# Scheduling of the second PE warm-up burst between the first modulation step and the first projection chunks

A Trainium2 kernel in Tile, reviewed for correctness before it was run.

## The reference

~~~python
import math
import jax, jax.numpy as jnp
from jax import lax
import numpy as np
D_MODEL = 2048
BATCH = 1
SEQ = 256
DEPTH = 1
DEC_BATCH = 8
DEC_SEQ = 1
PAST_LEN = 2048
PAGE_SIZE = 128
RET_HEADS = 8
RET_QK_DIM = D_MODEL // RET_HEADS
RET_V_DIM = 2 * RET_QK_DIM
D_RET_QK = RET_HEADS * RET_QK_DIM
D_RET_V = RET_HEADS * RET_V_DIM
RET_CHUNK = 128
ROPE_BASE = 10000.0
POOL_WINDOWS = (2, 4, 8, 16)
POOL_GROUPS = 4
D_POOL = D_MODEL
POOL_GROUP_DIM = D_POOL // POOL_GROUPS
POOL_STATE = 15
D_FF = 5632
CONV_W = 3
N_MOD = 6
EPS = 1e-6
GN_EPS = 1e-5
IN_SIZES = (D_RET_QK, D_RET_QK, D_RET_V, D_RET_V, D_POOL, D_MODEL, D_MODEL)
D_IN = D_RET_QK * 2 + D_RET_V * 2 + D_POOL + 2 * D_MODEL
kernel_name = 'retention_pool_convffn_hybrid_step'
def _rmsnorm(x, g):
    xf = x.astype(jnp.float32)
    y = xf * lax.rsqrt(jnp.mean(xf * xf, axis=-1, keepdims=True) + EPS)
    return (y * g.astype(jnp.float32)).astype(x.dtype)
def _rotary(x, pos):
    half = x.shape[-1] // 2
    inv = ROPE_BASE ** (-jnp.arange(half, dtype=jnp.float32) / half)
    ang = pos.astype(jnp.float32)[:, None] * inv[None, :]
    cos, sin = jnp.cos(ang), jnp.sin(ang)
    x1, x2 = x[..., :half], x[..., half:]
    return jnp.concatenate([x1 * cos - x2 * sin, x2 * cos + x1 * sin], axis=-1)
def _retention_chunk(S, q, k, v, log_g):
    L = q.shape[2]
    idx = jnp.arange(L, dtype=jnp.float32)
    diff = idx[:, None] - idx[None, :]
    decay = jnp.where(diff >= 0, jnp.exp(jnp.maximum(diff, 0.0)[None] * log_g[:, None, None]), 0.0)
    scores = jnp.einsum('bhld,bhmd->bhlm', q, k) * decay[None]
    q_dec = q * jnp.exp((idx[None, :] + 1.0) * log_g[:, None])[None, :, :, None]
    o = jnp.einsum('bhlm,bhmv->bhlv', scores, v) + jnp.einsum('bhld,bhdv->bhlv', q_dec, S)
    k_dec = k * jnp.exp((L - 1.0 - idx[None, :]) * log_g[:, None])[None, :, :, None]
    S_new = jnp.exp(L * log_g)[None, :, None, None] * S + jnp.einsum('bhmd,bhmv->bhdv', k_dec, v)
    return S_new, o
def _retention(q, k, v, S0):
    B, H, T, _ = q.shape
    chunk = RET_CHUNK if T % RET_CHUNK == 0 else T
    nc = T // chunk
    log_g = jnp.log(1.0 - 2.0 ** (-5.0 - jnp.arange(H, dtype=jnp.float32)))
    def blocks(a):
        return jnp.moveaxis(a.reshape(B, H, nc, chunk, a.shape[-1]), 2, 0)
    def step(S, blk):
        qc, kc, vc = blk
        return _retention_chunk(S, qc, kc, vc, log_g)
    S_fin, o = lax.scan(step, S0, (blocks(q), blocks(k), blocks(v)))
    o = jnp.moveaxis(o, 0, 2).reshape(B, H, T, v.shape[-1])
    return o, S_fin
def _group_norm_heads(o, g):
    mu = jnp.mean(o, axis=-1, keepdims=True)
    var = jnp.mean(jnp.square(o - mu), axis=-1, keepdims=True)
    y = (o - mu) * lax.rsqrt(var + GN_EPS)
    B, H, T, DV = o.shape
    return y.transpose(0, 2, 1, 3).reshape(B, T, H * DV) * g.astype(jnp.float32)
def _pool_mix(u_ext, pos0, T):
    P = POOL_STATE
    uf = u_ext.astype(jnp.float32)
    B = uf.shape[0]
    cs = jnp.concatenate([jnp.zeros((B, 1, D_POOL), jnp.float32), jnp.cumsum(uf, axis=1)], axis=1)
    t = jnp.arange(T, dtype=jnp.int32)
    outs = []
    for gi, w in enumerate(POOL_WINDOWS):
        sl = slice(gi * POOL_GROUP_DIM, (gi + 1) * POOL_GROUP_DIM)
        s = cs[:, P + 1:P + 1 + T, sl] - cs[:, P + 1 - w:P + 1 - w + T, sl]
        cnt = jnp.minimum(pos0 + t + 1, w).astype(jnp.float32)
        outs.append(s / cnt[None, :, None])
    return jnp.concatenate(outs, axis=-1) - uf[:, P:]
def _layer(x, c, pos0, S_ret, pool_prefix, conv_prefix, norm1_g, w_mod, b_mod, w_in, gn_g,
           w_proj_a, w_pool_grp, pool_scale, w_proj_b, w_out, norm2_g, w_up, conv_w, conv_b, w_down):
    B, T, _ = x.shape
    dt = x.dtype
    mod = (jax.nn.silu(c) @ w_mod + b_mod).reshape(B, N_MOD, D_MODEL)
    shift1, scale1, gate1, shift2, scale2, gate2 = [mod[:, i][:, None, :] for i in range(N_MOD)]
    h = _rmsnorm(x, norm1_g) * (1.0 + scale1) + shift1
    z = h @ w_in
    q, k, v, gr, u, ga, gb = jnp.split(z, [int(s) for s in np.cumsum(IN_SIZES)[:-1]], axis=-1)
    pos = pos0 + jnp.arange(T, dtype=jnp.int32)
    q = _rotary(q.astype(jnp.float32).reshape(B, T, RET_HEADS, RET_QK_DIM).transpose(0, 2, 1, 3), pos)
    k = _rotary(k.astype(jnp.float32).reshape(B, T, RET_HEADS, RET_QK_DIM).transpose(0, 2, 1, 3), pos)
    k = k * (RET_QK_DIM ** -0.5)
    v = v.astype(jnp.float32).reshape(B, T, RET_HEADS, RET_V_DIM).transpose(0, 2, 1, 3)
    o, S_new = _retention(q, k, v, S_ret.astype(jnp.float32))
    y_a = (_group_norm_heads(o, gn_g).astype(dt) * jax.nn.silu(gr)) @ w_proj_a
    u_ext = jnp.concatenate([pool_prefix.astype(dt), u], axis=1)
    p = _pool_mix(u_ext, pos0, T).astype(dt)
    p = jnp.einsum('btgc,gcd->btgd', p.reshape(B, T, POOL_GROUPS, POOL_GROUP_DIM), w_pool_grp)
    y_b = (p.reshape(B, T, D_POOL) * pool_scale) @ w_proj_b
    mixed = jax.nn.sigmoid(ga) * y_a + jax.nn.sigmoid(gb) * y_b
    x = x + gate1 * (mixed @ w_out)
    h2 = _rmsnorm(x, norm2_g) * (1.0 + scale2) + shift2
    up = h2 @ w_up
    ext = jnp.concatenate([conv_prefix.astype(dt), up], axis=1)
    conv = conv_b + sum(ext[:, j:j + T] * conv_w[j] for j in range(CONV_W))
    a, bg = jnp.split(conv, 2, axis=-1)
    x = x + gate2 * ((jax.nn.silu(a) * bg) @ w_down)
    return x, S_new, u_ext[:, -POOL_STATE:], ext[:, -(CONV_W - 1):]
def setup_inputs(seed: int = 0) -> dict:
    key = jax.random.key(seed)
    ks = jax.random.split(key, 24)
    f32 = jnp.float32
    nrm = lambda k, s, sc: jax.random.normal(k, s, f32) * sc
    L = DEPTH
    return {
        'x_prompt': nrm(ks[0], (BATCH, SEQ, D_MODEL), 1.0),
        'x_sample': nrm(ks[1], (DEC_BATCH, DEC_SEQ, D_MODEL), 1.0),
        'c_prompt': nrm(ks[2], (BATCH, D_MODEL), 1.0),
        'c_sample': nrm(ks[3], (DEC_BATCH, D_MODEL), 1.0),
        'state_ret': nrm(ks[4], (L, DEC_BATCH, RET_HEADS, RET_QK_DIM, RET_V_DIM), 1.0),
        'state_pool': nrm(ks[5], (L, DEC_BATCH, POOL_STATE, D_POOL), 1.0),
        'state_conv': nrm(ks[6], (L, DEC_BATCH, CONV_W - 1, 2 * D_FF), 1.0),
        'norm1_g': 1.0 + nrm(ks[7], (L, D_MODEL), 0.02),
        'w_mod': nrm(ks[8], (L, D_MODEL, N_MOD * D_MODEL), 0.1 * D_MODEL ** -0.5),
        'b_mod': nrm(ks[9], (L, N_MOD * D_MODEL), 0.1),
        'w_in': nrm(ks[10], (L, D_MODEL, D_IN), D_MODEL ** -0.5),
        'gn_g': 1.0 + nrm(ks[11], (L, D_RET_V), 0.02),
        'w_proj_a': nrm(ks[12], (L, D_RET_V, D_MODEL), D_RET_V ** -0.5),
        'w_pool_grp': nrm(ks[13], (L, POOL_GROUPS, POOL_GROUP_DIM, POOL_GROUP_DIM), POOL_GROUP_DIM ** -0.5),
        'pool_scale': 1.0 + nrm(ks[14], (L, D_POOL), 0.1),
        'w_proj_b': nrm(ks[15], (L, D_POOL, D_MODEL), D_POOL ** -0.5),
        'w_out': nrm(ks[16], (L, D_MODEL, D_MODEL), D_MODEL ** -0.5),
        'norm2_g': 1.0 + nrm(ks[17], (L, D_MODEL), 0.02),
        'w_up': nrm(ks[18], (L, D_MODEL, 2 * D_FF), D_MODEL ** -0.5),
        'conv_w': nrm(ks[19], (L, CONV_W, 2 * D_FF), CONV_W ** -0.5),
        'conv_b': nrm(ks[20], (L, 2 * D_FF), 0.02),
        'w_down': nrm(ks[21], (L, D_FF, D_MODEL), D_FF ** -0.5),
        'norm_f_g': 1.0 + nrm(ks[22], (D_MODEL,), 0.02),
    }
def reference(x_prompt, x_sample, c_prompt, c_sample, state_ret, state_pool, state_conv,
              norm1_g, w_mod, b_mod, w_in, gn_g, w_proj_a, w_pool_grp, pool_scale, w_proj_b,
              w_out, norm2_g, w_up, conv_w, conv_b, w_down, norm_f_g):
    xp, xs = x_prompt, x_sample
    rp, rs, pp, ps, cp, cs = [], [], [], [], [], []
    for l in range(DEPTH):
        lw = (norm1_g[l], w_mod[l], b_mod[l], w_in[l], gn_g[l], w_proj_a[l], w_pool_grp[l],
              pool_scale[l], w_proj_b[l], w_out[l], norm2_g[l], w_up[l], conv_w[l], conv_b[l], w_down[l])
        S0 = jnp.zeros((BATCH, RET_HEADS, RET_QK_DIM, RET_V_DIM), jnp.float32)
        pool0 = jnp.zeros((BATCH, POOL_STATE, D_POOL), xp.dtype)
        conv0 = jnp.zeros((BATCH, CONV_W - 1, 2 * D_FF), xp.dtype)
        xp, s_r, s_p, s_c = _layer(xp, c_prompt, 0, S0, pool0, conv0, *lw)
        rp.append(s_r.astype(xp.dtype)); pp.append(s_p); cp.append(s_c)
        xs, s_r, s_p, s_c = _layer(xs, c_sample, PAST_LEN, state_ret[l], state_pool[l], state_conv[l], *lw)
        rs.append(s_r.astype(state_ret.dtype)); ps.append(s_p.astype(state_pool.dtype)); cs.append(s_c.astype(state_conv.dtype))
    y_prompt = _rmsnorm(xp, norm_f_g)
    y_sample = _rmsnorm(xs, norm_f_g)
    return (y_prompt, y_sample, jnp.stack(rp), jnp.stack(rs), jnp.stack(pp), jnp.stack(ps), jnp.stack(cp), jnp.stack(cs))
_drawn_inputs = setup_inputs
def setup_inputs(seed=0):
    import zlib
    import numpy as np
    out = dict(_drawn_inputs(seed))
    spreads = {}
    factors = {'gn_g': 64.0, 'pool_scale': 8.0, 'norm2_g': 8.093, 'conv_b': 8.0, 'norm_f_g': 8.01}
    for name, (base, spread) in spreads.items():
        noise = np.random.default_rng([zlib.crc32(name.encode()), seed]).standard_normal(out[name].shape)
        drawn = base * np.exp(spread * noise) if base else spread * noise
        out[name] = __import__('jax').numpy.asarray(drawn.astype(out[name].dtype))
    for name, factor in factors.items():
        out[name] = (out[name] * factor).astype(out[name].dtype)
    return out
~~~

## The kernel before

This version passed the check below.

Parts that the change does not touch are left out, as marked.

~~~python
from contextlib import ExitStack
import numpy as np
import concourse.bacc as bacc
import concourse.bass as bass
import concourse.tile as tile
from concourse import mybir
from concourse.bass_utils import run_bass_kernel_spmd
F32 = mybir.dt.float32
F32R = mybir.dt.float32r
AF = mybir.ActivationFunctionType
ALU = mybir.AluOpType
PSUM = bass.MemoryType.PSUM
P = 128
D = 2048
KT = D // P
TP = 256
NS = 8
T = TP + NS
H = 8
DQK = 256
DV = 512
PAST = 2048
DFF = 5632
FB = DFF // P
FG = 4
EPS = 1e-6
GN_EPS = 1e-5
WINDOWS = (2, 4, 8, 16)
G_Q, G_K, G_V, G_GR, G_U, G_GA, G_GB = 0, 8, 16, 32, 48, 56, 64
V_G1, V_G2, V_GF, V_GN, V_PS, V_CB, V_CW, V_BM = 0, 16, 32, 48, 80, 96, 184, 448
V_N = 544
C_ID = 0
C_SELM = C_ID + P
C_SELQ = C_SELM + 9
C_KD = C_SELQ + 8
C_CNT = C_KD + 16
C_N = C_CNT + 64
N_RAW = 6
N_WARM = 8
# ... lines 40 to 65 left out
GAMMA = constants()[3]
# ... lines 67 to 89 left out
def build(ctx, tc, a):
    nc = tc.nc
    ve, sc, te, sy, gp = nc.vector, nc.scalar, nc.tensor, nc.sync, nc.gpsimd
    keep = ctx.enter_context(tc.tile_pool(name="keep", bufs=1))
    wts = ctx.enter_context(tc.tile_pool(name="wts", bufs=1))
    acts = ctx.enter_context(tc.tile_pool(name="acts", bufs=1))
    ps_acc = ctx.enter_context(tc.tile_pool(name="ps_acc", bufs=2, space=PSUM))
    acc_ring, n_acc, ps_x, px = [], [0], [], ExitStack()
    def psum_phase(name, small):
        px.close()
        pool = px.enter_context(tc.tile_pool(name=f"ps_{name}", bufs=3 if small else 1, space=PSUM))
        ps_x[:] = [pool]
        acc_ring[:] = [ps_acc, ps_acc] if small else [ps_acc, ps_acc, pool]
    def psx(name):
        return ps_x[0].tile([P, 512], F32, tag="psx", name=name)
    psum_phase("start", False)
    cs = keep.tile([P, KT, 9], F32, tag="hms", name="cs")
    sc.dma_start(out=cs, in_=a["cT"])
    vec = keep.tile([P, V_N], F32, tag="vec", name="vec")
    sc.dma_start(out=vec, in_=a["vec"])
    cst = keep.tile([P, C_N], F32, tag="cst", name="cst")
    sc.dma_start(out=cst, in_=a["cst"])
    eps = keep.tile([P, 2], F32, tag="eps", name="eps")
    ve.memset(eps[:, 0:1], EPS)
    ve.memset(eps[:, 1:2], GN_EPS)
    ones = keep.tile([P, P], F32, tag="ones", name="ones")
    ve.memset(ones, 1.0)
    ident = cst[:, C_ID:C_ID + P]
    def warm_sqrt(name, after):
        t = keep.tile([P, 1], F32, tag="warm", name=f"warm_{name}")
# ... lines 120 to 122 left out
    csil = keep.tile([P, KT, 32], F32, tag="csil", name="csil")
    ve.memset(csil, 0.0)
    tc.keep_in_program_order(sc.activation(out=csil[:, :, 0:9], in_=cs, func=AF.Silu))
    tc.keep_in_program_order(warm_sqrt("n1", eps[:, 0:1]))
    mod = [keep.tile([P, KT, 9], F32, tag=f"mod{i}", name=f"mod{i}") for i in range(6)]
    SH1, SC1, GT1, SH2, SC2, GT2 = range(6)
    def behind(ins, first):
        tc.add_manual_dep(ins.ins, first.ins.name, mybir.DependencyInfo(
            mybir.DependencyClass.NoSync, mybir.DependencyReason.DATA), reason="issue order")
    mark = {}
    def raw_chunk(src, name, nk=4):
        w = wts.tile([P, 4, 256], F32, tag="raw", name=name, bufs=N_RAW)
# ... lines 135 to 139 left out
    def split_loaded(w, name, nk):
        hi = wts.tile([P, 4, 256], F32R, tag="whi", name=f"wh_{name}", bufs=3)[:, 0:nk, :]
        lo = wts.tile([P, 4, 256], F32R, tag="wlo", name=f"wl_{name}", bufs=3)[:, 0:nk, :]
# ... lines 143 to 154 left out
    def gemm_part(acc, hi, lo, xh, xl, k0, nk, first, last):
        for b in range(2):
            for k in range(nk):
                cols = slice(b * P, (b + 1) * P)
                s, e = first and k == 0, last and k == nk - 1
                te.matmul(out=acc[:, b, :T], lhsT=hi[:, k, cols], rhs=xh[:, k0 + k, :], start=s, stop=False)
                te.matmul(out=acc[:, b, :T], lhsT=hi[:, k, cols], rhs=xl[:, k0 + k, :], start=False, stop=False)
                te.matmul(out=acc[:, b, :T], lhsT=lo[:, k, cols], rhs=xh[:, k0 + k, :], start=False, stop=e)
    def new_acc(name):
        n_acc[0] += 1
        return acc_ring[n_acc[0] % len(acc_ring)].tile([P, 2, 512], F32, tag="acc", name=f"acc_{name}")
# ... lines 166 to 178 left out
    def fold(i, k, src, dst):
        gcol = V_G1 if i == SC1 else V_G2
        g = vec[:, gcol + k.start:gcol + k.stop].unsqueeze(2).broadcast_to([P, k.stop - k.start, 9])
        ve.scalar_tensor_tensor(out=dst, in0=src, scalar=1.0, in1=g, op0=ALU.add, op1=ALU.mult)
    first_raw = []
    def mod1_steps(kt):
        mps = []
        def chunk(c):
            if c == 0:
                mps.append(ps_acc.tile([P, 512], F32, tag="mp", name=f"mp1_{kt}", bufs=1))
            w = raw_chunk(a["w_mod1"][kt, c], f"wm1_{kt}_{c}")
            if kt == 0:
                first_raw.append(w)
            for k in range(4):
                m = te.matmul(out=mps[0][32 * k:32 * k + 32, :256], lhsT=csil[:, 4 * c + k, :], rhs=w[:, k, :],
                              start=c == 0, stop=c == 3, tile_position=(0, 32 * k))
                if kt == 1 and c + k == 0:
                    tc.keep_in_program_order(m)
                if kt == 0 and c == 2 and k == 0:
                    behind(m, mark["pn"])
            if c < 3:
                return
            ms = keep.tile([P, 512], F32, tag="ms", name=f"ms1_{kt}")[:, 0:256]
# ... lines 202 to 207 left out
            for b, i in enumerate((SC1, SH1)):
                te.matmul(out=mt[:, b * 9:b * 9 + 9], lhsT=ms[:, b * P:(b + 1) * P],
                          rhs=cst[:, C_SELM:C_SELM + 9], start=True, stop=True)
            for b, i in enumerate((SC1, SH1)):
                ve.tensor_scalar(out=mod[i][:, kt, :], in0=mt[:, b * 9:b * 9 + 9], scalar1=mod_bias(i, k),
# ... lines 213 to 215 left out
    def mod2_steps(i):
        mps = []
        def step(kt, load=raw_chunk, c_in=csil):
            if kt == 0:
                mps.append(ps_acc.tile([P, 512], F32, tag="mp", name=f"mp2_{i}", bufs=1))
            ws = [load(a["w_mod2"][2 * (i - 2) + n, kt], f"wm2_{i}_{n}_{kt}") for n in range(2)]
            for j in range(4):
                te.matmul(out=mps[0][32 * j:32 * j + 32, :], lhsT=c_in[:, kt, :],
                          rhs=ws[j // 2][:, 2 * (j % 2):2 * (j % 2) + 2, :], start=kt == 0, stop=kt == KT - 1,
                          tile_position=(0, 32 * j))
            if kt < KT - 1:
                return
            ms = keep.tile([P, 512], F32, tag="ms", name=f"ms2_{i}")
            sc.copy(out=ms, in_=mps[0])
            mt = psx(f"mt2_{i}")
            for b in range(4):
                te.transpose(mt[:, b * P:(b + 1) * P], ms[:, b * P:(b + 1) * P], ident)
            ve.tensor_tensor(out=mod[i].rearrange("p (j b) c -> p b j c", b=4),
                             in0=mt.rearrange("p (b j c) -> p b j c", b=4, j=4)[:, :, :, 0:9],
                             in1=mod_bias(i, slice(0, KT)).rearrange("p (j b) -> p b j", b=4).unsqueeze(3)
                             .broadcast_to([P, 4, 4, 9]), op=ALU.add)
            if i == SC2:
                k = slice(0, KT)
                fold(SC2, k, mod[i], mod[i])
        return step, [call(step, kt) for kt in range(KT)]
    def rstd_from(pn, name):
        r = keep.tile([P, T], F32, tag="rstd", name=f"rstd_{name}")
        mark[name] = sc.activation(out=r, in_=pn[:, :T], func=AF.Sqrt, bias=eps[:, 0:1], scale=1.0 / D)
        ve.reciprocal(out=r, in_=r)
        return r
    def modulated(x, r, isc, ish, k0, nk, xh, xl, name):
        k = slice(k0, k0 + nk)
        ts = keep.tile([P, KT, NS], F32, tag="hms", name=f"hms_{name}_{k0}")[:, 0:nk, :]
        gp.tensor_tensor(out=ts, in0=x[:, k, TP:T], in1=r[:, TP:T].unsqueeze(1).broadcast_to([P, nk, NS]), op=ALU.mult)
        gp.tensor_tensor(out=ts, in0=ts, in1=mod[isc][:, k, 1:9], op=ALU.mult)
        gp.tensor_tensor(out=ts, in0=ts, in1=mod[ish][:, k, 1:9], op=ALU.add)
        split_act(ts, xh[:, k, TP:T], xl[:, k, TP:T])
        for j in range(k0, k0 + nk):
            t = keep.tile([P, TP], F32, tag="hm", name=f"hm_{name}_{j}", bufs=3)
            shift = mod[ish][:, j, 0:1]
            m = ve.scalar_tensor_tensor(out=t, in0=x[:, j, 0:TP], scalar=mod[isc][:, j, 0:1], in1=r[:, 0:TP],
                                        op0=ALU.mult, op1=ALU.mult)
            mark.setdefault("hm", m)
            mark.setdefault("hi", sc.activation(out=xh[:, j, 0:TP], in_=t, func=AF.Identity, bias=shift, scale=1.0))
            m = ve.scalar_tensor_tensor(out=xl[:, j, 0:TP], in0=t, scalar=shift, in1=xh[:, j, 0:TP].bitcast(F32),
                                        op0=ALU.add, op1=ALU.subtract)
            mark.setdefault("lo", m)
    dram = {
        "yb": tc.dram_tile([P, KT, T], F32, name="yb_scratch"),
        "sga": tc.dram_tile([P, KT, T], F32, name="sga_scratch"),
        "x1": tc.dram_tile([P, KT, T], F32, name="x1_scratch"),
    }
    h_hi = acts.tile([P, KT, T], F32R, tag="a_hi", name="h_hi")
    h_lo = acts.tile([P, KT, T], F32R, tag="a_lo", name="h_lo")
    mid = ExitStack()
    midp = mid.enter_context(tc.tile_pool(name="mid", bufs=1))
    x = midp.tile([P, KT, T], F32, tag="ya", name="x")
    hd = ExitStack()
    hq = hd.enter_context(tc.tile_pool(name="qkvg", bufs=2))
    raw_q, raw_k, raw_v, raw_gr = {}, {}, {}, {}
    def head_tiles(h):
        raw_q[h] = hq.tile([P, 2, T], F32, tag="q", name=f"q{h}")
        raw_k[h] = hq.tile([P, 2, T], F32, tag="k", name=f"k{h}")
        raw_v[h] = hq.tile([P, 4, T], F32, tag="v", name=f"v{h}")
        raw_gr[h] = hq.tile([P, 4, T], F32, tag="gr", name=f"gr{h}")
    def head_groups(h):
        return [
            (G_Q + h, raw_q[h][:, 0:2]), (G_K + h, raw_k[h][:, 0:2]),
            (G_V + 2 * h, raw_v[h][:, 0:2]), (G_V + 2 * h + 1, raw_v[h][:, 2:4]),
            (G_GR + 2 * h, raw_gr[h][:, 0:2]), (G_GR + 2 * h + 1, raw_gr[h][:, 2:4]),
        ]
    with tc.tile_pool(name="pooling", bufs=1) as pl:
        ue = [pl.tile([P, 4, 15 + T], F32, tag=f"ue{w}", name=f"ue{w}") for w in range(4)]
        sgb = pl.tile([P, KT, T], F32, tag="sgb", name="sgb")
        for i in range(4):
            sy.dma_start(out=x[:, 4 * i:4 * i + 4, :], in_=a["xT"][:, 4 * i:4 * i + 4, :])
        for w in range(4):
            gp.memset(ue[w][:, :, 0:15], 0.0)
        pn = psx("pn_n1")
        wm = psx("warm_pe")
        for i in range(4):
            k = slice(4 * i, 4 * i + 4)
            if i == 1:
                ve.tensor_tensor(out=sgb[:, k, :], in0=x[:, k, :], in1=x[:, k, :], op=ALU.mult)
            else:
                tc.keep_in_program_order(sc.activation(out=sgb[:, k, :], in_=x[:, k, :], func=AF.Square))
            if i:
                ve.tensor_tensor(out=sgb[:, 0:4, :], in0=sgb[:, 0:4, :], in1=sgb[:, k, :], op=ALU.add)
            for j in range(N_WARM):
                te.matmul(out=wm[:, 0:P], lhsT=ones, rhs=x[:, 4 * i, 0:P], start=True, stop=True)
        ve.tensor_tensor(out=sgb[:, 0:2, :], in0=sgb[:, 0:2, :], in1=sgb[:, 2:4, :], op=ALU.add)
        for j in range(2):
            mark["pn"] = te.matmul(out=pn[:, :T], lhsT=ones, rhs=sgb[:, j, :], start=j == 0, stop=j == 1)
        r1 = rstd_from(pn, "n1")
        head_tiles(0)
        groups = [(G_U + g, ue[g // 2][:, 2 * (g % 2):2 * (g % 2) + 2, 15:]) for g in range(8)]
        groups += head_groups(0)
        groups += [(G_GB + g, sgb[:, 2 * g:2 * g + 2, :]) for g in range(8)]
        def start_mods(k0, nk):
            out = []
            for kt in range(k0, k0 + nk):
                out += by_two(mod1_steps(kt))
                out.append(call(modulated, x, r1, SC1, SH1, kt, 1, h_hi, h_lo, "h"))
            return out
        def start_chunk(n0, k0, nk):
            ng = min(max(4 // nk, 1), len(groups) - n0)
            src = a["w_in0"][n0:n0 + ng, :, k0:k0 + nk, :].rearrange("n p k c -> p n k c")
            w = wts.tile([P, 4, 256], F32, tag="raw", name=f"w_st{k0}_{n0}", bufs=N_RAW)[:, 0:ng * nk, :]
            sy.dma_start(out=w.rearrange("p (n k) c -> p n k c", k=nk), in_=src)
            hi, lo = split_loaded(w, f"st{k0}_{n0}", ng * nk)
            for i in range(ng):
                g, dst = groups[n0 + i]
                acc = new_acc(f"st{k0}_{g}")
                ks = slice(i * nk, i * nk + nk)
                gemm_part(acc, hi[:, ks, :], lo[:, ks, :], h_hi, h_lo, k0, nk, True, True)
                if k0 == 0 and i % 2:
                    ve.tensor_copy(out=dst, in_=acc[:, :, :T])
                elif k0 == 0:
                    sc.copy(out=dst, in_=acc[:, :, :T])
                else:
                    ve.tensor_tensor(out=dst, in0=acc[:, :, :T], in1=dst, op=ALU.add)
                if k0 + nk == KT and g >= G_GB:
                    sc.activation(out=dst, in_=dst, func=AF.Sigmoid)
        pool_in, pool_out = {}, {}
        def pool_load(wi, after):
            us = pl.tile([P, 4, NS, 16], F32, tag="us", name=f"us{wi}")
            hold(us[:, 0, 0, 0:1], after)
            gp.dma_start(out=us, in_=a["state_pool"][:, 4 * wi:4 * wi + 4])
            return us
        def pool_windows(wi):
            w, u = WINDOWS[wi], ue[wi]
            us = pool_load(wi, mod[SC1][:, 9, 0:1])
            gp.tensor_copy(out=us[:, :, :, 15], in_=u[:, :, 15 + TP:])
            gp.dma_start(out=a["pool_s"][:, 4 * wi:4 * wi + 4], in_=us)
            gp.dma_start(out=a["pool_p"][:, 4 * wi:4 * wi + 4], in_=u[:, :, TP:TP + 15])
            src, lead, step, n = u, 0, 1, 15 + TP
            while step < w:
                t = pl.tile([P, 4, 15 + T], F32, tag=f"win{0 if step in (1, 4) else 1}", name=f"win{wi}_{step}")
                lead += step
                gp.tensor_tensor(out=t[:, :, lead:n], in0=src[:, :, lead:n], in1=src[:, :, lead - step:n - step],
                                 op=ALU.add)
                src, step = t, step * 2
            gp.tensor_tensor(out=src[:, :, 15:15 + w], in0=src[:, :, 15:15 + w],
                             in1=cst[:, C_CNT + 16 * wi:C_CNT + 16 * wi + w].unsqueeze(1).broadcast_to([P, 4, w]),
                             op=ALU.mult)
            ve.tensor_reduce(out=src[:, :, n:], in_=us[:, :, :, 16 - w:], axis=mybir.AxisListType.X, op=ALU.add)
            p = src[:, :, 15:]
            ve.scalar_tensor_tensor(out=p, in0=p, scalar=1.0 / w, in1=u[:, :, 15:], op0=ALU.mult, op1=ALU.subtract)
            pool_in[wi] = [pl.tile([P, 4, T], F32R, tag=f"p_{n}", name=f"p_{n}{wi}") for n in ("hi", "lo")]
            split_act(p, *pool_in[wi])
        def grouped(wi, g):
            if g == 0:
                pool_out[wi] = [pl.tile([P, 4, T], F32R, tag=f"ps_{n}", name=f"ps_{n}{wi}", bufs=2)
                                for n in ("hi", "lo")]
            ps_hi, ps_lo = pool_out[wi]
            acc = new_acc(f"pg{wi}_{g}")
            hi, lo = split_chunk(a["w_pool_grp"][2 * wi + g], f"pg{wi}_{g}")
            gemm_part(acc, hi, lo, *pool_in[wi], 0, 4, True, True)
            for b in range(2):
                kt = 2 * g + b
                scale = vec[:, V_PS + 4 * wi + kt:V_PS + 4 * wi + kt + 1]
                sc.mul(out=ps_hi[:, kt, :], in_=acc[:, b, :T], mul=scale)
                ve.scalar_tensor_tensor(out=ps_lo[:, kt, :], in0=acc[:, b, :T], scalar=scale,
                                        in1=ps_hi[:, kt, :].bitcast(F32), op0=ALU.mult, op1=ALU.subtract)
        def project_b(wi, g):
            acc = new_acc(f"pb{wi}_{g}")
            hi, lo = split_chunk(a["w_proj_b"][g, wi], f"pb{wi}_{g}")
            gemm_part(acc, hi, lo, *pool_out[wi], 0, 4, True, True)
            dst = y_b[:, 2 * g:2 * g + 2, :]
            if wi == 0:
                sc.copy(out=dst, in_=acc[:, :, :T])
            else:
                ve.tensor_tensor(out=dst, in0=acc[:, :, :T], in1=dst, op=ALU.add)
            if wi == 3:
                ve.tensor_tensor(out=dst, in0=dst, in1=sgb[:, 2 * g:2 * g + 2, :], op=ALU.mult)
                sy.dma_start(out=dram["yb"][:, 2 * g:2 * g + 2, :], in_=dst)
        parts = ((0, 1), (1, 2), (3, 3), (6, 3), (9, 3), (12, 4))
        run(start_mods(*parts[0]))
        for i in range(N_WARM):
            te.matmul(out=wm[:, 0:P], lhsT=ones, rhs=first_raw[3][:, 0, 0:P], start=True, stop=True)
        for i, (k0, nk) in enumerate(parts):
            ng = max(4 // nk, 1)
            chunks = [call(start_chunk, n, k0, nk) for n in range(0, len(groups), ng)]
            if i + 1 < len(parts):
                run(spread(chunks, start_mods(*parts[i + 1]), 0.9))
        pool = [call(pool_windows, 0)]
        grp = [[call(grouped, wi, g) for g in range(2)] for wi in range(4)]
        y_b = midp.tile([P, KT, T], F32, tag="ya", name="y_b")
        prj = [[call(project_b, wi, g) for g in range(8)] for wi in range(4)]
        run(chunks[:9] + pool + chunks[9:20] + grp[0] + chunks[20:])
        gt1 = mod2_steps(GT1)[1]
        for wi in range(4):
            ahead = [call(pool_windows, wi + 1)] if wi < 3 else []
            after = grp[wi + 1] if wi < 3 else []
            run(spread(ahead + prj[wi][:6] + after + prj[wi][6:], gt1[4 * wi:4 * wi + 4]))
    y_a = midp.tile([P, KT, T], F32, tag="ya", name="y_a")
    hp = hd.enter_context(tc.tile_pool(name="heads", bufs=1))
    psum_phase("heads", True)
    rot = hp.tile([P, 2 * T], F32, tag="rot", name="rot")
    gp.dma_start(out=rot, in_=a["rot"])
    qz = []
    for i in range(2):
        z = hp.tile([P, 2, 2, 32], F32, tag=f"qz{i}", name=f"qz{i}")
        ve.memset(z, 0.0)
        qz.append(z)
    def rotate(x0, x1, dst, scale, name):
        cos, sin = rot[:, 0:T], rot[:, T:2 * T]
        tt = hp.tile([P, 4, T], F32, tag="t4", name=f"rot_{name}")
        for i, (s, t) in enumerate(((x0, cos), (x1, sin), (x1, cos), (x0, sin))):
            ve.scalar_tensor_tensor(out=tt[:, i, :], in0=s, scalar=scale, in1=t, op0=ALU.mult, op1=ALU.mult)
        ve.tensor_tensor(out=dst[:, 0, :], in0=tt[:, 0, :], in1=tt[:, 1, :], op=ALU.subtract)
        ve.tensor_tensor(out=dst[:, 1, :], in0=tt[:, 2, :], in1=tt[:, 3, :], op=ALU.add)
    def head_use(h, n, src):
        dst = head_groups(h)[n][1]
        if n < 2:
            rotate(src[:, 0, :], src[:, 1, :], dst, (1.0, DQK ** -0.5)[n], f"{n}_{h}")
        elif n >= 4:
            sc.activation(out=dst, in_=src, func=AF.Silu)
        elif h:
            sc.copy(out=dst, in_=src)
    def head_group(h, n):
        return gemm(a["w_in"], [head_groups(h)[n][0]], h_hi, h_lo, KT, "in",
                    lambda g, acc: head_use(h, n, acc[:, :, :T]))
    y = {}
    def retention(h):
        q, k, v, gr = raw_q[h], raw_k[h], raw_v[h], raw_gr[h]
        z = qz[h % 2]
        st = {}
        def sample_rows():
            vsc = hp.tile([P, 4, 16, NS], F32, tag="s2", name=f"vsc{h}")
            gp.tensor_copy(out=vsc, in_=v[:, :, TP:T].unsqueeze(2).broadcast_to([P, 4, 16, NS]))
            vsp = psx(f"vsp{h}")
            for i in range(4):
                te.transpose(vsp[:, i * P:(i + 1) * P], vsc[:, i].rearrange("p r b -> p (r b)"), ident)
            st["vsr"] = hp.tile([P, DV], F32, tag="vsr", name=f"vsr{h}")
            sc.copy(out=st["vsr"], in_=vsp)
            for half in range(2):
                c = slice(4 * half, 4 * half + 4)
                gp.tensor_copy(out=z[:, half, :, c], in_=q[:, :, TP + 4 * half:TP + 4 * half + 4])
        def scores():
            dec = hp.tile([P, 384], F32, tag="dec", name=f"dec{h}")
            sy.dma_start(out=dec, in_=a["dec"][h])
            scp = psx(f"scp{h}")
            for m0, l0, c0, n in ((0, 0, 0, 256), (P, P, 256, 128)):
                for d in range(2):
                    te.matmul(out=scp[:, c0:c0 + n], lhsT=k[:, d, m0:m0 + P], rhs=q[:, d, l0:l0 + n],
                              start=d == 0, stop=d == 1)
            st["sct"] = hp.tile([P, 384], F32, tag="sct", name=f"sct{h}")
            ve.tensor_tensor(out=st["sct"], in0=scp[:, :384], in1=dec, op=ALU.mult)
            st["scs"] = [hp.tile([P, 256], F32R, tag=f"sc{n}", name=f"sc{n}{h}") for n in ("hi", "lo")]
            split_act(st["sct"][:, 0:256], *st["scs"])
        def values(m):
            vtp = psx(f"vtp{h}_{m}")
            for i in range(4):
                te.transpose(vtp[:, i * P:(i + 1) * P], v[:, i, m * P:(m + 1) * P], ident)
            vh = hp.tile([P, DV], F32R, tag=f"vh{m}", name=f"vh{h}_{m}")
            vl = hp.tile([P, DV], F32R, tag=f"vl{m}", name=f"vl{h}_{m}")
            if m:
                st["vt"] = hp.tile([P, DV], F32, tag="vt", name=f"vt{h}")
                sc.copy(out=st["vt"], in_=vtp)
            split_act(st["vt"] if m else vtp, vh, vl)
            st["vs", m] = vh, vl
        def keys():
            ktp = psx(f"ktp{h}")
            for m in range(2):
                for d in range(2):
                    te.transpose(ktp[:, m * 256 + d * P:m * 256 + (d + 1) * P], k[:, d, m * P:(m + 1) * P], ident)
                src, dec = ktp[:, m * 256:(m + 1) * 256], cst[:, C_KD + 2 * h + m:C_KD + 2 * h + m + 1]
                kh = hp.tile([P, DQK], F32R, tag=f"kh{m}", name=f"kh{h}_{m}")
                kl = hp.tile([P, DQK], F32R, tag=f"kl{m}", name=f"kl{h}_{m}")
                sc.mul(out=kh, in_=src, mul=dec)
                ve.scalar_tensor_tensor(out=kl, in0=src, scalar=dec, in1=kh.bitcast(F32),
                                        op0=ALU.mult, op1=ALU.subtract)
                st["kd", m] = kh, kl
        def prompt_out(i):
            if i == 0:
                st["o"] = hp.tile([P, 4, T], F32, tag="o", name=f"o{h}")
            op = psx(f"op{h}_{i}")
            (vh, vl), (sh, sl) = st["vs", 0], st["scs"]
            for j in range(2):
                vi = 2 * i + j
                c = slice(vi * P, (vi + 1) * P)
                out = op[:, j * 256:j * 256 + 256]
                te.matmul(out=out, lhsT=vh[:, c], rhs=sh, start=True, stop=False)
                te.matmul(out=out, lhsT=vh[:, c], rhs=sl, start=False, stop=False)
                te.matmul(out=out, lhsT=vl[:, c], rhs=sh, start=False, stop=False)
                te.matmul(out=out[:, P:], lhsT=st["vt"][:, c], rhs=st["sct"][:, 256:384], start=False, stop=True)
            sc.copy(out=st["o"][:, 2 * i:2 * i + 2, 0:TP], in_=op.rearrange("p (j t) -> p j t", j=2))
        def prompt_state(d):
            sp = psx(f"sp{h}_{d}")
            c = slice(d * P, (d + 1) * P)
            for m in range(2):
                (kh, kl), (vh, vl) = st["kd", m], st["vs", m]
                te.matmul(out=sp, lhsT=kh[:, c], rhs=vh, start=m == 0, stop=False)
                te.matmul(out=sp, lhsT=kh[:, c], rhs=vl, start=False, stop=False)
                te.matmul(out=sp, lhsT=kl[:, c], rhs=vh, start=False, stop=m == 1)
            so = hp.tile([P, DV], F32, tag="ev", name=f"so{h}_{d}")
            sc.copy(out=so, in_=sp)
            gp.dma_start(out=a["rp"][h, d * P:(d + 1) * P, :], in_=so)
        def sample(b):
            s = hp.tile([P, 2, DV], F32, tag="S", name=f"S{h}_{b}", bufs=5)
            gp.dma_start(out=s, in_=a["state_ret"][b, h].rearrange("(d p) v -> p d v", p=P))
            vb = hp.tile([P, DV], F32, tag="vb", name=f"vb{h}_{b}", bufs=2)
            ve.stream_shuffle(out=vb, in_=st["vsr"], mask=[b] * 32)
            sc.mul(out=s, in_=s, mul=GAMMA[h])
            for d in range(2):
                ve.scalar_tensor_tensor(out=s[:, d, :], in0=vb, scalar=k[:, d, TP + b:TP + b + 1],
                                        in1=s[:, d, :], op0=ALU.mult, op1=ALU.add)
            gp.dma_start(out=a["rs"][b, h].rearrange("(d p) v -> p d v", p=P), in_=s)
            st["S", b] = s
        def sample_q(half):
            if half == 0:
                st["qp"] = psx(f"qp{h}")
            for d in range(2):
                for j in range(4):
                    te.matmul(out=st["qp"][32 * j:32 * j + 32, :], lhsT=z[:, half, d, :],
                              rhs=st["S", 4 * half + j][:, d, :], start=half + d == 0, stop=half + d == 2,
                              tile_position=(0, 32 * j))
            if half:
                st["qs"] = hp.tile([P, DV], F32, tag="ev", name=f"qs{h}")
                sc.copy(out=st["qs"], in_=st["qp"])
        def sample_out():
            osp = psx(f"osp{h}")
            for i in range(4):
                te.matmul(out=osp[:, i * NS:(i + 1) * NS], lhsT=st["qs"][:, i * P:(i + 1) * P],
                          rhs=cst[:, C_SELQ:C_SELQ + NS], start=True, stop=True)
            ve.tensor_copy(out=st["o"][:, :, TP:T], in_=osp[:, 0:4 * NS].rearrange("p (i b) -> p i b", i=4))
        def head_sum(src, name):
            s2 = hp.tile([P, 2, T], F32, tag="s2", name=f"s2_{name}_{h}")
            ve.tensor_tensor(out=s2, in0=src[:, 0:2, :], in1=src[:, 2:4, :], op=ALU.add)
            ve.tensor_tensor(out=s2[:, 0, :], in0=s2[:, 0, :], in1=s2[:, 1, :], op=ALU.add)
            mp = psx(f"mean_{name}_{h}")
            te.matmul(out=mp[:, :T], lhsT=ones, rhs=s2[:, 0, :], start=True, stop=True)
            return mp[:, :T]
        def centre():
            o = st["o"]
            mu = head_sum(o, "mu")
            ve.scalar_tensor_tensor(out=o, in0=mu.unsqueeze(1).broadcast_to([P, 4, T]), scalar=-1.0 / DV, in1=o,
                                    op0=ALU.mult, op1=ALU.add)
            st["t4"] = hp.tile([P, 4, T], F32, tag="t4", name=f"t4_{h}")
            sc.activation(out=st["t4"], in_=o, func=AF.Square)
        def gate():
            o = st["o"]
            var = head_sum(st["t4"], "var")
            r = keep.tile([P, T], F32, tag="rstd", name=f"gnr{h}")
            sc.activation(out=r, in_=var, func=AF.Sqrt, bias=eps[:, 1:2], scale=1.0 / DV)
            ve.reciprocal(out=r, in_=r)
            for i in range(4):
                ve.scalar_tensor_tensor(out=gr[:, i, :], in0=gr[:, i, :],
                                        scalar=vec[:, V_GN + 4 * h + i:V_GN + 4 * h + i + 1], in1=o[:, i, :],
                                        op0=ALU.mult, op1=ALU.mult)
            ve.tensor_tensor(out=gr, in0=gr, in1=r.unsqueeze(1).broadcast_to([P, 4, T]), op=ALU.mult)
            yh = hp.tile([P, 4, T], F32R, tag="yh", name=f"yh{h}")
            yl = hp.tile([P, 4, T], F32R, tag="yl", name=f"yl{h}")
# ... lines 570 to 578 left out
    def project(h, g):
        acc = new_acc(f"pa{h}_{g}")
        hi, lo = split_chunk(a["w_proj_a"][g, h], f"pa{h}_{g}")
        gemm_part(acc, hi, lo, *y[h], 0, 4, True, True)
        dst = y_a[:, 2 * g:2 * g + 2, :]
        if h == 0:
# ... lines 585 to 587 left out
    def gate_a(g):
        def use(_, acc):
            s = hp.tile([P, 2, DV], F32, tag="S", name=f"sga{g}", bufs=5)[:, :, :T]
# ... lines 591 to 608 left out
    m_hi = acts.tile([P, KT, T], F32R, tag="a_hi", name="m_hi")
    m_lo = acts.tile([P, KT, T], F32R, tag="a_lo", name="m_lo")
    for g in range(8):
        k = slice(2 * g, 2 * g + 2)
        sga = hp.tile([P, 2, DV], F32, tag="S", name=f"sgr{g}", bufs=5)[:, :, :T]
        sy.dma_start(out=sga, in_=dram["sga"][:, k, :])
        yb = hp.tile([P, 2, DV], F32, tag="S", name=f"ybr{g}", bufs=5)[:, :, :T]
# ... lines 616 to 629 left out
    def square_part(kt, b, dst, pool, norm, t0, t1):
        q = pool.tile([P, T], F32, tag="t1", name=f"rql_{norm}_{b}_{t0}", bufs=2)[:, 0:t1 - t0]
        sc.activation(out=q, in_=dst[:, kt, t0:t1], func=AF.Square)
        te.matmul(out=pns[norm][:, t0:t1], lhsT=ones, rhs=q, start=False, stop=b == 1, skip_group_check=t0 > 0)
    def residual(acc, xin, gate, g, dst, pool, norm):
        for b in range(2):
# ... lines 636 to 639 left out
        if g == 0:
            sums[norm] = pool.tile([P, 2, T], F32, tag="ssum", name=f"ssum_{norm}", bufs=1)
            sc.activation(out=sums[norm], in_=dst[:, k, :], func=AF.Square)
        elif g < 7:
            q = pool.tile([P, 2, T], F32, tag="t2", name=f"rsq_{norm}_{g}", bufs=4)
            sc.activation(out=q, in_=dst[:, k, :], func=AF.Square)
            ve.tensor_tensor(out=sums[norm], in0=sums[norm], in1=q, op=ALU.add)
        if g == 6:
            warm_sqrt(norm, sums[norm][:, 0, 0:1])
            pns[norm] = psx(f"pn_{norm}")
            for b in range(2):
                te.matmul(out=pns[norm][:, :T], lhsT=ones, rhs=sums[norm][:, b, :], start=b == 0, stop=False)
    sums, pns = {}, {}
    x1 = midp.tile([P, KT, T], F32, tag="ya", name="x1")
    with tc.tile_pool(name="res", bufs=2) as rp:
# ... lines 655 to 657 left out
        def loads_ahead(g):
            for n in range(2):
                w = rp.tile([P, 4, 256], F32, tag="rawx", name=f"wm2_ahead_{g}_{n}", bufs=KT)
# ... lines 661 to 664 left out
        c_late = rp.tile([P, KT, 32], F32, tag="c_late", name="c_late", bufs=1)
        gt2, rest = mod2_steps(GT2)
        xbs = {}
        def load_x(g):
            xbs[g] = rp.tile([P, 2, T], F32, tag="xb", name=f"xb{g}")
# ... lines 670 to 683 left out
    h2_hi = acts.tile([P, KT, T], F32R, tag="a_hi", name="h2_hi")
    h2_lo = acts.tile([P, KT, T], F32R, tag="a_lo", name="h2_lo")
# ... lines 686 to 688 left out
    with tc.tile_pool(name="ffn", bufs=1) as fp:
        f_hi = fp.tile([P, FB, T], F32R, tag="f_hi", name="f_hi")
        f_lo = fp.tile([P, FB, T], F32R, tag="f_lo", name="f_lo")
        cw = vec[:, V_CW:V_CW + 6 * FB].rearrange("p (j s f) -> p j s f", j=3, s=2)
        def conv_state(ig):
            cols = slice(FG * ig, FG * ig + FG)
            stc = fp.tile([P, 2, FG, 2, NS], F32, tag="stc", name=f"stc{ig}", bufs=2)
            gp.dma_start(out=stc, in_=a["state_conv"][:, ig])
            cso = fp.tile([P, 2, FG, 18], F32, tag="cso", name=f"cso{ig}", bufs=2)
            scv = fp.tile([P, 2, FG, NS], F32, tag="scv", name=f"scv{ig}", bufs=2)
# ... lines 699 to 705 left out
        def conv_gate(i, u, cso, scv):
            c = fp.tile([P, 2, T], F32, tag="t2", name=f"cv{i}", bufs=4)
# ... lines 708 to 716 left out
            s = fp.tile([P, T], F32, tag="t1", name=f"ffs{i}", bufs=2)
# ... lines 718 to 729 left out
        x2 = acts.tile([P, KT, T], F32, tag="a_hi", name="x2")
        yo = acts.tile([P, 2, KT, T // 2], F32, tag="a_lo", name="yo")
        r3 = keep.tile([P, T], F32, tag="rstd", name="r3")
# ... lines 733 to 740 left out
        def last_group(xb):
# ... lines 742 to 747 left out
            for n in range(2):
                t = slice(n * T // 2, (n + 1) * T // 2)
                for b in range(2):
                    cols = slice(b * P, (b + 1) * P)
                    for i, (hi, lo) in enumerate(ws):
                        for k in range(4):
                            kk, end = 4 * (nch - ahead + i) + k, i == ahead - 1 and k == 3
                            for w, f, e in ((hi, f_hi, False), (hi, f_lo, False), (lo, f_hi, end)):
                                te.matmul(out=accs[b][:, 0, t], lhsT=w[:, k, cols], rhs=f[:, kk, t],
                                          start=False, stop=e and not n, skip_group_check=n > 0)
                    kt = 14 + b
# ... lines 759 to 762 left out
        for g in range(8):
            k = slice(2 * g, 2 * g + 2)
            xb = fp.tile([P, 2, T], F32, tag="t2", name=f"xb2_{g}", bufs=4)
# ... lines 766 to 774 left out
_OUTS = {
# ... lines 776 to 787 left out
def layout(i):
# ... lines 789 to 791 left out
    up = i["w_up"][0].reshape(D, 2, FB, P).transpose(0, 2, 1, 3).reshape(D, 2 * DFF)
    wm, wi = i["w_mod"][0], i["w_in"][0]
    first = [*range(G_U, G_U + 8), G_Q, G_K, G_V, G_V + 1, G_GR, G_GR + 1, *range(G_GB, G_GB + 8)]
    vec = np.concatenate([
# ... lines 796 to 799 left out
    return {
# ... lines 801 to 805 left out
        "dec": dec,
        "w_mod1": blocks(np.stack([wm[:, D:2 * D].reshape(D, KT, P), wm[:, :D].reshape(D, KT, P)], 2).reshape(D, -1)),
        "w_mod2": wm[:, 2 * D:].reshape(KT, P, 8, 4, 256).transpose(2, 0, 1, 3, 4),
        "w_in0": np.stack([wi[:, 256 * g:256 * g + 256].reshape(KT, P, 256).transpose(1, 0, 2) for g in first]),
        "w_in": blocks(i["w_in"][0]),
# ... lines 811 to 820 left out
def kernel(**inputs):
# ... lines 822 to 824 left out
    for name, v in arrays.items():
        a[name] = nc.dram_tensor(f"in_{name}", v.shape, mybir.dt.from_np(v.dtype), kind="ExternalInput").ap()
    for name, shape in _OUTS.items():
        a[name] = nc.dram_tensor(f"out_{name}", shape, F32, kind="ExternalOutput").ap()
    with tile.TileContext(nc, schedule_with_timeline_sim=True) as tc, ExitStack() as ctx:
        build(ctx, tc, a)
    r = run_bass_kernel_spmd(nc, [{f"in_{k}": v for k, v in arrays.items()}], core_ids=[0]).results[0]
# ... lines 832 to 846 left out
~~~

## The change

The kernel issues throwaway matmuls so that the PE clock is warm when the real projections start. The second burst of `N_WARM` matmuls reads the fourth raw weight chunk, so it starts once that load has landed. The change marks each of these matmuls with `tc.keep_in_program_order`, as is already done for the first matmul of modulation step 1. The scheduler should then leave the burst where it is written, directly ahead of the first projection chunks.

~~~diff
--- before.py
+++ after.py
@@ -391,9 +391,10 @@
                 sy.dma_start(out=dram["yb"][:, 2 * g:2 * g + 2, :], in_=dst)
         parts = ((0, 1), (1, 2), (3, 3), (6, 3), (9, 3), (12, 4))
         run(start_mods(*parts[0]))
         for i in range(N_WARM):
-            te.matmul(out=wm[:, 0:P], lhsT=ones, rhs=first_raw[3][:, 0, 0:P], start=True, stop=True)
+            m = te.matmul(out=wm[:, 0:P], lhsT=ones, rhs=first_raw[3][:, 0, 0:P], start=True, stop=True)
+            tc.keep_in_program_order(m)
         for i, (k0, nk) in enumerate(parts):
             ng = max(4 // nk, 1)
             chunks = [call(start_chunk, n, k0, nk) for n in range(0, len(groups), ng)]
             if i + 1 < len(parts):
~~~

## The check

The check is the build for the chip, then a run in the instruction-level simulator with its race detector on. The run must end, and the outputs must be finite and agree with the reference within bounds. The ways it can end:

A. it passes
B. a data race: two accesses to the same memory (SBUF, PSUM or DRAM) that nothing orders, a PSUM bank conflict among them
C. a semaphore race: a wait that different increments can meet, or an increment or clear that is not ordered with a wait and can change what the wait sees
D. deadlock or hang: instructions wait on each other for ever, whether the build finds the cycle, the simulator stops, or the run times out
E. NaN or inf turns up in an output or on the way
F. wrong values: finite, but they differ from the reference by more than the check allows
G. a read of memory that was never written or still holds another tile's data, or an access out of bounds
H. the build refuses the kernel: no space, an operand or instruction that the hardware rules do not allow, or a check of the builder such as low-precision accumulation
I. the chip stops the program with an error

## The review, before the run

The arithmetic does not change. `wm` is scratch that no output reads, so the question is whether the added order can be satisfied.

**PSUM budget in the start phase.** `psum_phase("start", False)` opens its pool with `bufs=1`.
- `ps_acc` holds two `acc` tiles of two banks each plus `mp`, which makes five banks.
- The phase pool holds one two-bank `acc` and one `psx` bank.
- The total is eight banks, so tag `psx` has exactly one slot.

**Who uses that slot.** `pn = psx("pn_n1")` and `wm = psx("warm_pe")` share the tag. A slot is taken at first write.
- `wm` is written first, by the warm-up matmuls in the `for i in range(4)` square loop.
- `pn` is first written later, at `mark["pn"] = te.matmul(out=pn[:, :T], ...)`.
- `pn` therefore waits for the release of `wm`, and a release depends on every access to the tile.
- The last accesses to `wm` are the eight matmuls of the changed loop, which the code writes after `pn`.

**Why the old version built.** The second burst was free to move. It needs only `ones`, `wm` and the DMA into `first_raw[3]`. That raw chunk is the fourth of `N_RAW = 6` slots, so its load waits for nothing on PE. The scheduler could hoist the burst above `pn`, free the bank, then issue `pn`, the Sqrt and the rest.

**What the change does.** The definition of `keep_in_program_order` is not shown. Its existing PE use marks one matmul, at `kt == 1 and c + k == 0`. No other PE use is visible, and a mark on a lone matmul means something only if it fixes that matmul against the unmarked PE work around it. Read that way, each burst matmul must follow all earlier PE instructions, including both `pn` matmuls. The cycle is then:
1. The burst waits in PE order for `pn`.
2. `pn` waits for the only `psx` slot.
3. That slot waits for the release of `wm`.
4. The release waits for the burst.

`behind(m, mark["pn"])` adds more stuck work: the `c == 2` matmul of `mod1_steps(0)` also sits behind `pn`, and the burst follows it in program order. More buffers for the raw weights would not help. The cycle would show as a slot deadlock during the build's scheduling.

**The other reading.** If marked instructions are ordered only among themselves on an engine, the PE chain is the eight burst matmuls, then the first matmul of `mod1_steps(1)`. The burst can still precede `pn`, and the kernel passes. This is the main doubt.

**Checked and found safe.**
- ScalarE marks: Silu, the Sqrt warm-up and the three Squares are unchanged and come earlier.
- `first_raw[3]` exists: `run(start_mods(*parts[0]))` runs all four chunks of `kt == 0`, each of which appends.
- Shapes: `ones` is [128,128] and the rhs is [128,128] F32, written to `wm[:, 0:P]` within one bank. This is the same as before.
- Uninitialised reads: the raw chunk is fully loaded with `nk=4`, and nobody reads `wm`.
- Accumulation bits: every burst matmul has `start=True, stop=True`, and `wm` has its bank to itself while it lives.
- Races and semaphores: Tile still generates every wait, and the change removes no dependency.
- Numerics: no operand of a real result changes.

**Least trusted place:** `tc.keep_in_program_order(m)` on a write to `wm`, a tile whose single slot `pn` needs earlier in program order.

Chances: A 28%, B 1%, C 1%, D 66%, E 0.5%, F 1%, G 1%, H 1%, I 0.5%.

Forecast: D.

## The result

The version deadlocked.

~~~text
DeadlockException: Deadlock detected!
Tile pn_n1_122 (needed by I-164, InstMatmult from kernel.py::308) is waiting for a slot of tag 'psx' of pool 'ps_start' (bufs=1); all of that tag's slots are held by warm_pe_123.
Tile wm1_1_2_313 (needed by I-314, InstDMACopy from kernel.py::135) is waiting for a slot of tag 'raw' of pool 'wts' (bufs=6); all of that tag's slots are held by w_st0_0_224, w_st0_4_275, wm1_0_2_186, wm1_0_3_192, wm1_1_0_263, wm1_1_1_269.
If the tiles on a line above must be live at the same time, raise bufs= for their tag or give some of them another tag.
  line 830, in kernel: with tile.TileContext(nc, schedule_with_timeline_sim=True) as tc, ExitStack() as ctx:
~~~

## The repair

A later version passed the same check. Against the failing version:

~~~diff
--- before.py
+++ after.py
@@ -286,29 +286,29 @@
         ]
     with tc.tile_pool(name="pooling", bufs=1) as pl:
         ue = [pl.tile([P, 4, 15 + T], F32, tag=f"ue{w}", name=f"ue{w}") for w in range(4)]
         sgb = pl.tile([P, KT, T], F32, tag="sgb", name="sgb")
         for i in range(4):
             sy.dma_start(out=x[:, 4 * i:4 * i + 4, :], in_=a["xT"][:, 4 * i:4 * i + 4, :])
         for w in range(4):
             gp.memset(ue[w][:, :, 0:15], 0.0)
         pn = psx("pn_n1")
-        wm = psx("warm_pe")
+        wm = ps_acc.tile([P, 2, 512], F32, tag="acc", name="warm_pe0")
         for i in range(4):
             k = slice(4 * i, 4 * i + 4)
             if i == 1:
                 ve.tensor_tensor(out=sgb[:, k, :], in0=x[:, k, :], in1=x[:, k, :], op=ALU.mult)
             else:
                 tc.keep_in_program_order(sc.activation(out=sgb[:, k, :], in_=x[:, k, :], func=AF.Square))
             if i:
                 ve.tensor_tensor(out=sgb[:, 0:4, :], in0=sgb[:, 0:4, :], in1=sgb[:, k, :], op=ALU.add)
             for j in range(N_WARM):
-                te.matmul(out=wm[:, 0:P], lhsT=ones, rhs=x[:, 4 * i, 0:P], start=True, stop=True)
+                te.matmul(out=wm[:, 0, 0:P], lhsT=ones, rhs=x[:, 4 * i, 0:P], start=True, stop=True)
         ve.tensor_tensor(out=sgb[:, 0:2, :], in0=sgb[:, 0:2, :], in1=sgb[:, 2:4, :], op=ALU.add)
         for j in range(2):
             mark["pn"] = te.matmul(out=pn[:, :T], lhsT=ones, rhs=sgb[:, j, :], start=j == 0, stop=j == 1)
         r1 = rstd_from(pn, "n1")
         head_tiles(0)
         groups = [(G_U + g, ue[g // 2][:, 2 * (g % 2):2 * (g % 2) + 2, 15:]) for g in range(8)]
         groups += head_groups(0)
         groups += [(G_GB + g, sgb[:, 2 * g:2 * g + 2, :]) for g in range(8)]
         def start_mods(k0, nk):
@@ -385,20 +385,21 @@
             if wi == 0:
                 sc.copy(out=dst, in_=acc[:, :, :T])
             else:
                 ve.tensor_tensor(out=dst, in0=acc[:, :, :T], in1=dst, op=ALU.add)
             if wi == 3:
                 ve.tensor_tensor(out=dst, in0=dst, in1=sgb[:, 2 * g:2 * g + 2, :], op=ALU.mult)
                 sy.dma_start(out=dram["yb"][:, 2 * g:2 * g + 2, :], in_=dst)
         parts = ((0, 1), (1, 2), (3, 3), (6, 3), (9, 3), (12, 4))
         run(start_mods(*parts[0]))
+        wm = ps_acc.tile([P, 2, 512], F32, tag="acc", name="warm_pe1")
         for i in range(N_WARM):
-            m = te.matmul(out=wm[:, 0:P], lhsT=ones, rhs=first_raw[3][:, 0, 0:P], start=True, stop=True)
+            m = te.matmul(out=wm[:, 0, 0:P], lhsT=ones, rhs=first_raw[3][:, 0, 0:P], start=True, stop=True)
             tc.keep_in_program_order(m)
         for i, (k0, nk) in enumerate(parts):
             ng = max(4 // nk, 1)
             chunks = [call(start_chunk, n, k0, nk) for n in range(0, len(groups), ng)]
             if i + 1 < len(parts):
                 run(spread(chunks, start_mods(*parts[i + 1]), 0.9))
         pool = [call(pool_windows, 0)]
         grp = [[call(grouped, wi, g) for g in range(2)] for wi in range(4)]
         y_b = midp.tile([P, KT, T], F32, tag="ya", name="y_b")
~~~

## Which parts matter

Each of these was run through the same check:

- only the part of the repair at lines 295 to 295 (from `wm = psx("warm_pe")`) of the failing version: was refused by the build ("IndexError: slice (Some(0), Some(128), None) for dimension 1 is out of range [0, 2] for [128, 2, 512] /   line 831, in kernel: build(ctx, tc, a) /   line 305, in build: te.matmul(out=wm[:, 0:P], lhsT=ones, rhs=x[:, 4 * i, 0:P], start=True, stop=True)")
- only the part of the repair at lines 305 to 305 (from `te.matmul(out=wm[:, 0:P], lhsT=ones, rhs=x[:, 4 * i, 0:P], start=True,`) of the failing version: was refused by the build ("IndexError: too many indices for AP: access pattern is 2-dimensional, but 3 were indexed /   line 831, in kernel: build(ctx, tc, a) /   line 305, in build: te.matmul(out=wm[:, 0, 0:P], lhsT=ones, rhs=x[:, 4 * i, 0:P], start=True, stop=True)")
- only the part of the repair at lines 394 to 395 (from `for i in range(N_WARM):`) of the failing version: passed the check

## Why

The fault is one PSUM tile, `wm`, kept live across the first write of `pn` while both need the same single slot. The new marks then fix the tile's last use after that write.

**Slots.** `psum_phase("start", False)` opens the phase pool with `bufs=1`. Both `pn = psx("pn_n1")` and `wm = psx("warm_pe")` use tag `psx`, so one slot serves both.

**Code order.**
1. The holder, `wm`, is first written at line 305, by the warm-up matmuls in the square loop.
2. The waiter, `pn`, is first written at line 308, `mark["pn"] = te.matmul(out=pn[:, :T], ...)`.
3. The holder's last accesses come later still, in the eight matmuls at line 395.

Line 308 therefore waits for `wm` to be released, and the release waits for line 395. With the marks, line 395 in turn waits, directly or through other instructions, for line 308. The tool's first line shows the first of these waits: `pn_n1_122`, needed by a matmul from line 308, waits for `psx`, which is held by `warm_pe_123`.

**Why the version before built.** With one slot, `pn` could be written only after all eight burst matmuls had been scheduled. That version must therefore have run the burst ahead of `pn`, earlier than its written place. The marks took away that freedom.

**The second line of the message.** `raw` is a downstream jam. The matmul of `mod1_steps(0)` with `c == 2` and `k == 0` is placed `behind(m, mark["pn"])`, so `wm1_0_2` stays held. `wm1_0_3` is `first_raw[3]`, which the stuck burst reads. The first matmul of `mod1_steps(1)` carries its own mark and comes after the burst, and `wm1_1_0` is its weight. With six slots full, the load of `wm1_1_2` cannot start. No repair line touches `N_RAW`, so this line needed no cure of its own.

**The repair.** The part at lines 394 to 395 passed alone. It gives the second burst a new tile, `wm = ps_acc.tile([P, 2, 512], F32, tag="acc", name="warm_pe1")`, and indexes it as `wm[:, 0, 0:P]`. The first `wm` then has its last access at line 305, before `pn` in code order, so its slot is free for `pn` without anything from line 395. The marks stay. This removes the cycle and does not merely silence the check.

Lines 295 and 305 move the first burst to tag `acc` as well. They are not needed to pass. Each alone was refused for an index mismatch, because tile and index must change together. The two together without lines 394 to 395 were not run; line 395 would still index the three-dimensional tile as `wm[:, 0:P]`.

**The tool's hint.** Raising `psx` to two slots does not fit. Two `acc` tiles of two banks, one `mp`, one phase `acc` of two banks and one `psx` already make eight banks, all that the Trainium skill's PSUM page gives a partition (not run).

**Not settled.** The body of `keep_in_program_order` is not shown. The runs show that the marked burst ended up behind `pn`. They do not show whether it was ordered against every earlier PE instruction or held through a later one, such as the `c == 2` matmul. Why `w_st0_0` and `w_st0_4` were still held is also not shown.

## On a chip

It does no harm on a chip, because the exception is raised while the kernel is being scheduled and no program comes out of the build. This rests on the tool message, which points at the `tile.TileContext` line inside `kernel`.

## The review in hindsight

The review was right, and chose D. The deciding step was listing first and last writes on the one `psx` slot: "`wm` is written first", "`pn` is first written later", and "The last accesses to `wm` are the eight matmuls of the changed loop, which the code writes after `pn`." Its four-step cycle agrees with the first line of the message, which shows the second and third steps. Its remark that the `c == 2` matmul is also stuck behind `pn`, and that more raw buffers would not help, fits the second line and the repair.

There are two weak points, both small, and neither is a false statement. It said the old scheduler "could hoist the burst above `pn`". With one slot and `wm` written first, it had to, because otherwise the old version could not have built. Saying so would have shown that any mark which really moved the burst to its written place must close the cycle.

It also argued that "a mark on a lone matmul means something only if it fixes that matmul against the unmarked PE work around it". That is a plausible inference about a helper whose body is not shown. The review itself gave the other reading as its main doubt. The result fits the inference but does not prove it.

## What to carry to other kernels

When a change pins instructions to program order, list for each tile they touch the first and last access in code order, and the other tiles of its tag that are first written in between. If, at some point in code order, the tiles of that tag already written and still to be accessed outnumber the slots, the unpinned version could be built only because the scheduler moved some access out of code order. Where no data passes between the two uses, end the first tile's life early and give the later use its own tile, as the passing part did; a longer slot list in the deadlock message may be only the jam behind the first line.
